# A change to a kernel

A Trainium2 kernel in Tile for eight cores. Each change is traced through the code before it is run; then its result is given, and at the end why.

## The inputs

From the reference program:

~~~python
D_MODEL = 1024
BATCH = 1
SEQ = 256
DEPTH = 1
HEAD_DIM = 64
N_ATTN_HEADS = (D_MODEL // 2) // HEAD_DIM
ATTN_WIDTH = N_ATTN_HEADS * HEAD_DIM
MOBA_BLOCK = 256
MOBA_TOPK = 3
Q_CHUNK = 128
SGU_WIDTH = D_MODEL // 2
N_SGU_GROUPS = 8
SGU_GROUP_DIM = SGU_WIDTH // N_SGU_GROUPS
SGU_CHUNK = 128
D_FF = 4 * D_MODEL
N_MOD = 6
IN_WIDTH = 3 * ATTN_WIDTH + 2 * SGU_WIDTH + 2 * D_MODEL
EPS = 1e-6
kernel_name = "hybrid_moba_gmlp_adaln_block"
_first_inputs = setup_float32
_narrow_inputs = setup_float32
_drawn_inputs = setup_float32
def setup_float32(seed: int = 0) -> dict:
    key = jax.random.key(0)
    ks = jax.random.split(key, 16)
    f32 = jnp.float32
    nrm = lambda k, shape, s: jax.random.normal(k, shape, f32) * s
    return {
        "x": nrm(ks[0], (BATCH, SEQ, D_MODEL), 1.0),
        "c": nrm(ks[1], (BATCH, D_MODEL), 1.0),
        "w_ada": nrm(ks[2], (DEPTH, D_MODEL, N_MOD * D_MODEL), 0.5 * D_MODEL ** -0.5),
        "b_ada": nrm(ks[3], (DEPTH, N_MOD * D_MODEL), 0.01),
        "g_mix": 1.0 + nrm(ks[4], (DEPTH, D_MODEL), 0.01),
        "w_in": nrm(ks[5], (DEPTH, D_MODEL, IN_WIDTH), D_MODEL ** -0.5),
        "w_proj_attn": nrm(ks[6], (DEPTH, ATTN_WIDTH, D_MODEL), ATTN_WIDTH ** -0.5),
        "g_sgu": 1.0 + nrm(ks[7], (DEPTH, SGU_WIDTH), 0.01),
        "w_sgu": nrm(ks[8], (DEPTH, N_SGU_GROUPS, SGU_CHUNK, SGU_CHUNK), SGU_CHUNK ** -0.5),
        "b_sgu": 1.0 + nrm(ks[9], (DEPTH, N_SGU_GROUPS, SGU_CHUNK), 0.01),
        "w_proj_sgu": nrm(ks[10], (DEPTH, SGU_WIDTH, D_MODEL), SGU_WIDTH ** -0.5),
        "w_out": nrm(ks[11], (DEPTH, D_MODEL, D_MODEL), D_MODEL ** -0.5),
        "g_ffn": 1.0 + nrm(ks[12], (DEPTH, D_MODEL), 0.01),
        "w_ff1": nrm(ks[13], (DEPTH, D_MODEL, D_FF), D_MODEL ** -0.5),
        "w_ff2": nrm(ks[14], (DEPTH, D_FF, D_MODEL), D_FF ** -0.5),
        "g_final": 1.0 + nrm(ks[15], (D_MODEL,), 0.01),
    }
def setup_float32(seed=0):
    import zlib
    import numpy as np
    out = dict(_first_inputs(seed))
    spreads = {}
    factors = {'b_ada': 3.749, 'g_mix': 8.0, 'g_sgu': 8.0, 'b_sgu': 8.0, 'g_ffn': 8.0, 'g_final': 5.676}
    for name, (base, spread) in spreads.items():
        noise = np.random.default_rng([zlib.crc32(name.encode()), seed]).standard_normal(out[name].shape)
        drawn = base * np.exp(spread * noise) if base else spread * noise
        out[name] = jnp.asarray(drawn.astype(out[name].dtype))
    for name, factor in factors.items():
        out[name] = (out[name] * factor).astype(out[name].dtype)
    return out
def setup_float32(seed=0):
    out = dict(_narrow_inputs(seed))
    wider = {'g_sgu': 10.09, 'b_sgu': 7.06, 'g_ffn': 6.21, 'g_final': 6.26}
    for name, times in wider.items():
        mean = out[name].mean()
        out[name] = (mean + times * (out[name] - mean)).astype(out[name].dtype)
    return out
def setup_float32(seed=0):
    import zlib
    import numpy as np
    out = dict(_drawn_inputs(seed))
    spreads = {}
    factors = {}
    for name, (base, spread) in spreads.items():
        noise = np.random.default_rng([zlib.crc32(name.encode()), seed]).standard_normal(out[name].shape)
        drawn = base * np.exp(spread * noise) if base else spread * noise
        out[name] = jnp.asarray(drawn.astype(out[name].dtype))
    for name, factor in factors.items():
        out[name] = (out[name] * factor).astype(out[name].dtype)
    return out
def setup_inputs():
    return {k: jnp.asarray(v).astype(jnp.bfloat16) for k, v in setup_float32(0).items()}
~~~

## The kernel

This version passes the check below.

~~~python
from concourse import mybir, bass
bf = mybir.dt.bfloat16
f32 = mybir.dt.float32
ACT = mybir.ActivationFunctionType
OP = mybir.AluOpType
AX = mybir.AxisListType
ALL = ("core_a", "core_b", "hbm")
EPS = 1e-6
def input_shard_spec():
    return {
        "c": (None, ALL),
        "w_ada": (None, ALL, None),
        "w_proj_attn": (None, None, ALL),
        "w_proj_sgu": (None, None, ALL),
        "w_out": (None, None, ALL),
        "g_sgu": (None, ALL),
        "w_sgu": (None, ALL, None, None),
        "b_sgu": (None, ALL, None),
        "w_ff1": (None, None, ALL),
        "w_ff2": (None, ALL, None),
        "g_final": (ALL,),
    }
def kernel(tc, ins, outs):
    nc = tc.nc
    with tc.sbuf_pool(name="sb", bufs=1) as sb, tc.psum_pool(name="ps", bufs=1) as pp, tc.manual_schedule():
        body(tc, nc, sb, pp, ins, outs)
def body(tc, nc, sb, pp, ins, outs):
    def T(name, shape, dt=bf):
        return sb.tile(shape, dt, name=name)
    def P(bank, shape, dt=f32, name=None):
        return pp.tile(shape, dt, tag=f"b{bank}", name=name or f"ps{nc.next_id()}")
    cT = T("cT", [128, 1])
    stk = T("stk", [48, 128])
    stg = [T(f"stg{h}", [8, 128]) for h in "ab"]
    ada0 = T("ada0", [128, 2048])
    ada1 = T("ada1", [128, 4096])
    x = T("x", [128, 2, 1024])
    wa = T("wa", [128, 8, 5, 64])
    wg = T("wg", [128, 2, 8, 128])
    wsg = T("wsg", [128, 128])
    bsg = T("bsg", [1, 128])
    gsg = T("gsg", [128, 1])
    gfb = T("gfb", [128, 128])
    wpa = T("wpa", [128, 4, 128])
    wps = T("wps", [128, 4, 128])
    wo = T("wo", [128, 8, 128])
    wf1 = T("wf1", [128, 8, 512])
    wf2 = T("wf2", [128, 4, 1024])
    e0 = T("e0", [128, 8, 16], f32)
    e0b = T("e0b", [128, 8, 8], f32)
    e0c = T("e0c", [128, 8, 3], f32)
    e0d = T("e0d", [128, 8, 1], f32)
    e1 = T("e1", [128, 8, 2], f32)
    e2o = T("e2o", [128, 4, 256])
    e2s = T("e2s", [128, 4, 256])
    tok = [(0, 64), (64, 128), (128, 256)]
    TW = [64, 64, 128]
    e3 = [T(f"e3{p}", [128, 8, TW[p]]) for p in range(3)]
    e4 = [T(f"e4{p}", [128, 8, TW[p] + 2 * (p == 1)]) for p in range(3)]
    s4 = T("s4", [8, 256])
    parts = [(0, 128), (128, 192), (192, 256)]
    W = [b - a for a, b in parts]
    e5 = [T(f"e5{p}", [128, 8, W[p]]) for p in range(3)]
    e6 = [T(f"e6{p}", [W[p], 8, 128]) for p in range(3)]
    s6 = [T(f"s6{p}", [W[p], 8, 1], f32) for p in range(3)]
    bufs = [e0, e0b, e0c, e0d, e1, e2o, e2s, *e3, *e4, s4, *e5, *e6, *s6]
    d = ins
    w = d["w_in"][0]
    SYNC = mybir.DependencyInfo(mybir.DependencyClass.Sync, mybir.DependencyReason.DATA)
    paced = []
    L = {}
    G = {}
    def load(name, out, in_, lag=4):
        i = nc.sync.dma_start(out=out, in_=in_)
        if lag:
            tc.add_manual_dep(i.ins, paced[-lag].ins.name, SYNC, reason="pace")
        paced.append(i)
        L[name] = i
    nc.scalar.dma_start(out=ada0[:, 0:1024], in_=d["w_ada"][0, :, 0:1024])
    nc.scalar.preload_act_table(ACT.Tanh)
    nc.sync.dma_start(out=cT[:], in_=d["c"][0].rearrange("(p o) -> p o", o=1))
    nc.sync.dma_start(out=ada0[:, 1024:2048], in_=d["w_ada"][0, :, 1024:2048])
    nc.sync.dma_start(out=stk[:], in_=d["b_ada"][0].rearrange("(m p) -> m p", p=128))
    for j in range(2):
        load("x", x[:, j], d["x"][0, j * 128:(j + 1) * 128], lag=0)
    pid = nc.sync.partition_id()
    pid_pe = nc.tensor.partition_id()
    off = {"u": 1536, "vs": 2048, "q": 0, "k": 512, "v": 1024}
    for s, nm in enumerate(("u", "vs", "q", "k", "v")):
        if nm == "v":
            load("wsg", wsg[:], d["w_sgu"][0, 0])
        load(nm, wa[:, :, s, :], w[:, bass.ds(pid * 64 + off[nm], 64)].rearrange("(k p) n -> p k n", p=128), lag=(0, 0, 4, 4, 5)[s])
    for i in range(2):
        for h in range(2):
            load("wg", wg[:, i, 4 * h:4 * h + 4], w[512 * h:512 * h + 512, bass.ds(pid * 128 + 2560 + 1024 * i, 128)].rearrange("(k p) n -> p k n", p=128), lag=5)
    load("wpa", wpa[:], d["w_proj_attn"][0].rearrange("(p j) n -> p j n", j=4), lag=0)
    load("wps", wps[:], d["w_proj_sgu"][0].rearrange("(p j) n -> p j n", j=4), lag=0)
    for i, (a, b) in enumerate(((0, 512), (512, 1536), (1536, 2560), (2560, 3072))):
        if i == 3:
            nc.sync.dma_start(out=gfb[:], in_=d["g_final"][:].partition_broadcast(128))
        load(f"ada{i}", ada1[:, a:b], d["w_ada"][0, :, 2048 + a:2048 + b], lag=0)
    for i in range(2):
        load(f"wo{i}", wo[:, 4 * i:4 * i + 4], d["w_out"][0].rearrange("(p k) n -> p k n", k=8)[:, 4 * i:4 * i + 4], lag=0)
    for i in range(3):
        load(f"wf1{i}", wf1[:, i], d["w_ff1"][0, 128 * i:128 * i + 128], lag=0)
    for i in range(3, 8):
        load(f"wf1{i}", wf1[:, i], d["w_ff1"][0, 128 * i:128 * i + 128], lag=0)
    for i in range(4):
        load(f"wf2{i}", wf2[:, i], d["w_ff2"][0, 128 * i:128 * i + 128], lag=0 if i == 0 else 4)
    load("ada4", ada1[:, 3072:4096], d["w_ada"][0, :, 5120:6144])
    ident = T("ident", [128, 128])
    nc.vector.memset(ident[:], 0.0)
    wz = T("wz", [128, 512])
    nc.vector.memset(wz[:], 0.0)
    cm = T("cm", [128, 128])
    nc.vector.memset(cm[:], 0.0)
    eps = T("eps", [128, 1], f32)
    nc.vector.memset(eps[:], EPS)
    ones = T("ones", [128, 1])
    nc.vector.memset(ones[:], 1.0)
    orow = T("orow", [1, 64])
    nc.vector.memset(orow[:], 1.0)
    mhalf = T("mhalf", [128, 2], f32)
    nc.vector.memset(mhalf[:], -0.5)
    avg8 = T("avg8", [8, 128])
    nc.vector.memset(avg8[:], 1.0 / 1024)
    nc.gpsimd.affine_select(out=ident[:], in_=ident[:], compare_op=OP.not_equal, fill=1.0, base=0,
                            pattern=[[-1, 128]], channel_multiplier=1)
    warm_ps = P(0, [128, 512], name="warm")
    def warm(n, N=512):
        for _ in range(n):
            nc.tensor.matmul(warm_ps[:, 0:N], wz[:, 0:128], wz[:, 0:N], start=True, stop=True)
    with tc.collective(replica_groups=[list(range(8))], shared_outs=[b[:] for b in bufs], sems=len(bufs)) as cc:
        def xchg(buf, src, dst=None, **kw):
            i = [k for k, b in enumerate(bufs) if b is buf][0]
            inc = cc.remote_dma_broadcast_einops(buf[:] if dst is None else dst, src, remote_sem=cc.sems[i], **kw)
            cc.wait_inc(cc.sems[i], inc, acquire=[buf[:]])
        nc.gpsimd.dma_start(out=stg[0][:], in_=d["g_mix"][0].rearrange("(m p) -> m p", p=128))
        nc.gpsimd.dma_start(out=stg[1][:], in_=d["g_ffn"][0].rearrange("(m p) -> m p", p=128))
        nc.gpsimd.dma_start(out=bsg[:], in_=d["b_sgu"][0])
        nc.gpsimd.dma_start(out=gsg[64:128], in_=d["g_sgu"][0].rearrange("(p o) -> p o", o=1))
        cf = T("cf", [128, 1], f32)
        th = T("th", [128, 1], f32)
        ca = T("ca", [128, 1])
        nc.scalar.activation(th[:], cT[:], ACT.Tanh, scale=0.5)
        nc.scalar.preload_act_table(ACT.Sqrt)
        nc.vector.tensor_scalar(cf[:], cT[:], 0.5, None, OP.mult)
        nc.vector.scalar_tensor_tensor(ca[:], th[:], 1.0, cf[:], OP.add, OP.mult)
        id8 = T("id8", [48, 48])
        nc.vector.tensor_scalar(id8[:], ident[0:48, 0:48], 0.125, None, OP.mult)
        nc.vector.tensor_scalar(id8[:, 16:24], ident[0:48, 16:24], 1.0 / 16, None, OP.mult)
        warm(6)
        pm = P(5, [128, 16])
        for j in range(16):
            G[f'pma{j}'] = nc.tensor.matmul(pm[:, j:j + 1], ada0[:, j * 128:(j + 1) * 128], ca[:], start=j == 0, stop=False, skip_group_check=True)
        nc.tensor.matmul(pm[:], stk[:], id8[:, 0:16], start=False, stop=True, skip_group_check=True)
        psT = P(6, [128, 48])
        nc.tensor.matmul(psT[:], stk[:], id8[:], start=True, stop=True)
        m0 = T("m0", [128, 16], f32)
        G['m0'] = nc.vector.tensor_copy(m0[:], pm[:])
        xchg(e0, m0[:], repeat="R p f -> S p R f")
        nc.gpsimd.affine_select(out=cm[:], in_=cm[:], compare_op=OP.is_ge, fill=-1e30, base=0,
                                pattern=[[-1, 128]], channel_multiplier=1)
        junk = T("junk", [128, 2, 1024])
        ss = T("ss", [128, 2, 2], f32)
        sa = T("sa", [128, 2], f32)
        r1 = T("r1", [128, 2], f32)
        st8 = T("st8", [128, 48], f32)
        gm = T("gm", [128, 16], f32)
        nc.vector.memset(ss[:], 0.0)
        psG = P(7, [128, 16], bf)
        nc.scalar.activation(junk[:, 0, 0:512], x[:, 0, 0:512], ACT.Square, scale=1.0 / 32, accum_out=ss[:, 0, 0:1])
        nc.scalar.activation(junk[:, 1], x[:, 1], ACT.Square, scale=1.0 / 32, accum_out=ss[:, 0, 1:2])
        mod1 = T("mod1", [128, 16], f32)
        A1 = T("A1", [128, 8], f32)
        nc.vector.scalar_tensor_tensor(junk[:, 0, 512:1024], x[:, 0, 512:1024], 1.0 / 1024, x[:, 0, 512:1024], OP.mult, OP.mult, accum_out=ss[:, 1, 0:1])
        nc.vector.tensor_copy(st8[:], psT[:])
        xb = [P(1, [128, 3, 256], bf), P(2, [128, 3, 256], bf), P(3, [128, 2, 256], bf)]
        xT = [xb[0][:, 0], xb[0][:, 1], xb[0][:, 2], xb[1][:, 0], xb[2][:, 0], xb[2][:, 1], xb[1][:, 1], xb[1][:, 2]]
        korder = (0, 1, 3, 2, 4, 6, 5, 7)
        for j in range(2):
            for k in (0, 1, 2, 3, 6, 4, 5, 7):
                nc.tensor.transpose(xT[k][:, j * 128:(j + 1) * 128], x[:, j, k * 128:(k + 1) * 128], ident[:])
            if j == 0:
                for h in range(2):
                    nc.tensor.transpose(psG[:, 8 * h:8 * h + 8], stg[h][:], ident[0:8, 0:8])
        nc.vector.tensor_reduce(mod1[:], e0[:].rearrange("p r m -> p m r"), AX.X, OP.add)
        nc.vector.tensor_copy(gm[:], psG[:])
        nc.vector.scalar_tensor_tensor(A1[:], mod1[:, 8:16], 1.0, gm[:, 0:8], OP.add, OP.mult)
        hT = T("hT", [128, 8, 258])
        nc.gpsimd.tensor_copy(hT[:, :, 256], mod1[:, 0:8])
        warm(1, 256)
        r1h = T("r1h", [128, 2])
        r1b = T("r1b", [128, 256], f32)
        pr1 = P(6, [128, 2, 128])
        nc.vector.scalar_tensor_tensor(sa[:], ss[:, 0], EPS, ss[:, 1], OP.add, OP.add)
        nc.scalar.activation(sa[:], sa[:], ACT.Sqrt)
        for i, k in enumerate((0, 1, 2, 4, 5)):
            if i == 2:
                nc.vector.reciprocal(r1[:], sa[:])
                nc.gpsimd.tensor_copy(r1h[:], r1[:])
            nc.vector.tensor_scalar(hT[:, k, 0:256], xT[k], A1[:, k:k + 1], None, OP.mult)
        for k in (3, 6, 7):
            nc.scalar.activation(hT[:, k, 0:256], xT[k], ACT.Copy, scale=A1[:, k:k + 1])
        nc.scalar.preload_act_table(ACT.Gelu_apprx_tanh)
        dgg = T("dgg", [128, 64])
        gsf = T("gsf", [128, 1], f32)
        nc.gpsimd.tensor_copy(gsf[64:128], gsg[64:128])
        nc.gpsimd.tensor_scalar(dgg[64:128], ident[64:128, 64:128], gsf[64:128], None, OP.mult)
        wsm = T("wsm", [128, 128])
        nc.gpsimd.affine_select(out=wsm[:], in_=wsg[:], compare_op=OP.is_ge, fill=0.0, base=0,
                                pattern=[[-1, 128]], channel_multiplier=1)
        puv = P(5, [128, 257])
        pqk = P(7, [128, 257])
        pw = P(6, [128, 128], bf)
        def proj(acc, s0, s1, i):
            nc.tensor.matmul(acc[:], wa[:, korder[i], s0:s1, :].rearrange("p a b -> p (a b)"), hT[:, korder[i], 0:acc.shape[1]], start=i == 0, stop=i == 7, skip_group_check=True)
        guv = T("guv", [128, 256])
        uT = guv[0:64]
        vsT = guv[64:128]
        buv = T("buv", [128, 1], f32)
        zuv = T("zuv", [128, 256], f32)
        sq1 = T("sq1", [128, 256])
        qT = T("qT", [64, 256])
        kT = T("kT", [64, 256])
        bqh = T("bqh", [64, 1])
        wcT = T("wcT", [128, 128])
        for i in range(8):
            proj(puv, 0, 2, i)
            if i == 3:
                for j in range(2):
                    nc.tensor.matmul(pr1[:, j], r1h[:, j:j + 1].to_broadcast([128, 128]), ident[:], start=True, stop=True)
                nc.vector.tensor_copy(r1b[:], pr1[:].rearrange("p a b -> p (a b)"))
        nc.vector.tensor_copy(buv[:], puv[:, 256:257])
        nc.vector.tensor_tensor(zuv[:], puv[:, 0:256], r1b[:], OP.mult)
        nc.scalar.activation(guv[:], zuv[:], ACT.Gelu_apprx_tanh, bias=buv[:])
        S = [P(3, [128, 128]), P(2, [128, 256])]
        nc.tensor.matmul(S[1][:, 128:256], ident[:], cm[:], start=True, stop=False, skip_group_check=True)
        nc.tensor.matmul(S[0][:], ident[:], cm[:], start=True, stop=False, skip_group_check=True)
        for i in range(8):
            proj(pqk, 2, 4, i)
        nc.tensor.transpose(pw[:], wsm[:], ident[:])
        nc.scalar.preload_act_table_set("exp_and_others")
        nc.vector.tensor_tensor(kT[:], pqk[64:128, 0:256], r1b[64:128], OP.mult)
        for j in (1, 0):
            qs = slice(j * 128, (j + 1) * 128)
            nc.vector.scalar_tensor_tensor(qT[:, qs], pqk[0:64, qs], 0.125, r1b[0:64, qs], OP.mult, OP.mult)
            if j:
                nc.vector.tensor_scalar(bqh[:], pqk[0:64, 256:257], 0.125, None, OP.mult)
        G['sq1'] = nc.gpsimd.tensor_tensor(sq1[64:128], vsT[:], vsT[:], OP.mult)
        pvs = P(4, [128, 2])
        pvt = P(5, [128, 2, 64])
        vss = T("vss", [128, 2], f32)
        for j in range(2):
            nc.tensor.matmul(pvs[:, j:j + 1], sq1[64:128, j * 128:(j + 1) * 128], ones[64:128], start=True, stop=True)
        G['vss'] = nc.vector.tensor_scalar(vss[:], pvs[:], 1.0 / 512, EPS / 8, OP.mult, OP.add)
        xchg(e1, vss[:], repeat="R p f -> S p R f")
        nc.tensor.matmul(S[1][:], qT[:, 128:256], kT[:], start=False, stop=False, skip_group_check=True)
        nc.tensor.matmul(S[1][:], bqh[:].to_broadcast([64, 128]), kT[:], start=False, stop=True, skip_group_check=True)
        nc.tensor.matmul(S[0][:], bqh[:].to_broadcast([64, 128]), kT[:, 0:128], start=False, stop=False, skip_group_check=True)
        nc.tensor.matmul(S[0][:], qT[:, 0:128], kT[:, 0:128], start=False, stop=True, skip_group_check=True)
        for j in range(2):
            nc.tensor.matmul(pvt[:, j], vsT[:, j * 128:(j + 1) * 128], dgg[64:128], start=True, stop=True)
        nm = T("nm", [128, 2], f32)
        sm = T("sm", [128, 2], f32)
        Pr = T("Pr", [128, 384])
        sl = [slice(0, 128), slice(128, 384)]
        for j in (1, 0):
            nc.vector.tensor_reduce(nm[:, j:j + 1], S[j][:], AX.X, OP.max, negate=True)
            nc.scalar.activation(Pr[:, sl[j]], S[j][:], ACT.Exp, bias=nm[:, j:j + 1], accum_out=sm[:, j:j + 1])
        pv = P(7, [128, 2, 64])
        pbv = P(1, [128, 64])
        for k in range(8):
            nc.tensor.matmul(pbv[:], hT[:, k, 256:257].to_broadcast([128, 128]), wa[:, k, 4, :], start=k == 0, stop=k == 7)
        for j in range(2):
            for k in range(8):
                nc.tensor.matmul(pv[:, j], hT[:, k, j * 128:(j + 1) * 128], wa[:, k, 4, :], start=k == 0, stop=k == 7)
        vsum = T("vsum", [128, 2], f32)
        rv = T("rv", [128, 2], f32)
        vn = T("vn", [128, 2, 64])
        v = T("v", [128, 2, 64])
        bvb = T("bvb", [128, 64], f32)
        ri = T("ri", [128, 2])
        nc.vector.tensor_copy(bvb[:], pbv[:])
        nc.vector.tensor_reduce(vsum[:], e1[:].rearrange("p r j -> p j r"), AX.X, OP.add)
        nc.gpsimd.tensor_tensor(rv[:], vsum[:], mhalf[:], OP.pow)
        for j in range(2):
            nc.vector.scalar_tensor_tensor(v[:, j], pv[:, j], r1[:, j:j + 1], bvb[:], OP.mult, OP.add)
        with nc.allow_low_precision("row scale"):
            nc.vector.reciprocal(ri[:], sm[:])
        pg = [P(1, [128, 257]), P(4, [128, 257])]
        zg = T("zg", [128, 2, 256], f32)
        bg = T("bg", [128, 2], f32)
        tg = [T(f"tg{i}", [128, 256], f32) for i in range(2)]
        def gate(i, lo, hi):
            for k in range(lo, hi):
                nc.tensor.matmul(pg[i][:], wg[:, i, k], hT[:, k, 0:257], start=k == 0, stop=k == 7)
        def gact(i):
            nc.vector.tensor_scalar(bg[:, i:i + 1], pg[i][:, 256:257], 0.5, None, OP.mult)
            nc.vector.tensor_tensor(zg[:, i], pg[i][:, 0:256], r1b[:], OP.mult)
            nc.scalar.activation(tg[i][:], zg[:, i], ACT.Tanh, scale=0.5, bias=bg[:, i:i + 1])
        pPT = [P(3, [128, 128], bf), P(2, [128, 256], bf)]
        PT = [T(f"PT{j}", [128, 128 + 128 * j]) for j in range(2)]
        pz = P(6, [64, 2, 128])
        for j in range(2):
            nc.tensor.transpose(pPT[1][:, j * 128:(j + 1) * 128], Pr[:, (j + 1) * 128:(j + 2) * 128], ident[:])
        nc.tensor.transpose(pPT[0][:], Pr[:, 0:128], ident[:])
        nc.scalar.copy(PT[1][:], pPT[1][:])
        nc.vector.tensor_copy(PT[0][:], pPT[0][:])
        G['wcT'] = nc.vector.tensor_copy(wcT[:], pw[:])
        for j in range(2):
            nc.scalar.activation(vn[:, j], pvt[:, j], ACT.Copy, scale=rv[:, j:j + 1])
        po = P(7, [64, 256])
        pd = P(4, [64, 256])
        for j in range(2):
            nc.tensor.matmul(pd[:, j * 128:(j + 1) * 128], ri[:, j:j + 1].to_broadcast([128, 64]), ident[:], start=True, stop=True)
        rd = T("rd", [64, 256], f32)
        nc.vector.tensor_copy(rd[:], pd[:])
        nc.tensor.matmul(po[:, 128:256], v[:, 0], PT[1][:, 0:128], start=True, stop=False)
        nc.tensor.matmul(po[:, 128:256], v[:, 1], PT[1][:, 128:256], start=False, stop=True)
        nc.tensor.matmul(po[:, 0:128], v[:, 0], PT[0][:], start=True, stop=True)
        nc.tensor.matmul(pz[:], orow[:], bsg[:].unsqueeze(1).to_broadcast([1, 2, 128]), start=True, stop=False, skip_group_check=True)
        for j in range(2):
            nc.tensor.matmul(pz[:, j], vn[:, j], wcT[:], start=False, stop=j == 1, skip_group_check=True)
        oT = T("oT", [64, 256])
        G['oT'] = nc.vector.tensor_tensor(oT[:], po[:], rd[:], OP.mult)
        xchg(e2o, oT[:], repeat="R (p j) t -> S (R p) j t", sizes={"j": 4})
        gate(0, 0, 8)
        gate(1, 0, 8)
        sT = T("sT", [64, 256])
        G['sT'] = nc.vector.tensor_tensor(sT[:], pz[:].rearrange("p a b -> p (a b)"), uT[:], OP.mult)
        xchg(e2s, sT[:], repeat="R (p j) t -> S (R p) j t", sizes={"j": 4})
        gact(0)
        mc = T("mc", [128, 8, 3], f32)
        nc.vector.tensor_scalar(mc[:, :, 2], gm[:, 8:16], 0.125, None, OP.mult)
        nc.vector.tensor_scalar(bg[:, 1:2], pg[1][:, 256:257], 0.5, None, OP.mult)
        for hs in (slice(0, 128), slice(128, 256)):
            nc.vector.tensor_tensor(zg[:, 1, hs], pg[1][:, hs], r1b[:, hs], OP.mult)
            nc.scalar.activation(tg[1][:, hs], zg[:, 1, hs], ACT.Tanh, scale=0.5, bias=bg[:, 1:2])
        ya = P(2, [128, 256])
        ys = [P(3, [128, 128]), P(6, [128, 128])]
        ta = [T(f"ta{h}", [128, 128], f32) for h in "ab"]
        tb = [T(f"tb{p}", [128, TW[p]], f32) for p in range(3)]
        mg = [T(f"mg{p}", [128, TW[p]]) for p in range(3)]
        for j in range(4):
            nc.tensor.matmul(ya[:], wpa[:, j], e2o[:, j], start=j == 0, stop=j == 3)
        for h in range(2):
            for j in range(4):
                nc.tensor.matmul(ys[h][:], wps[:, j], e2s[:, j, h * 128:(h + 1) * 128], start=j == 0, stop=j == 3)
        pm1 = P(5, [128, 3, 8])
        for j in range(24):
            G[f'pm1{j}'] = nc.tensor.matmul(pm1[:, j // 8, j % 8:j % 8 + 1], ada1[:, j * 128:(j + 1) * 128], ca[:], start=True, stop=True)
        mb = T("mb", [128, 8], f32)
        stv = st8[:, 16:48].rearrange("p (m k) -> p m k", k=8)
        nc.scalar.preload_act_table_set("natural_log_exp_and_others")
        pxo = P(7, [128, 2, 128], bf)
        for j in range(2):
            nc.tensor.transpose(pxo[:, j], x[:, j, bass.ds(pid_pe * 128, 128)], ident[:])
        xoT = T("xoT", [128, 256], f32)
        nc.scalar.copy(xoT[:], pxo[:].rearrange("p a b -> p (a b)"))
        own = T("own", [128, 3], f32)
        g1A = T("g1A", [128, 1], f32)
        A2 = T("A2", [128, 1], f32)
        xoA = T("xoA", [128, 256], f32)
        Dg = T("Dg", [128, 128])
        def latemod():
            nc.vector.tensor_reduce(own[:], e0c[:].rearrange("p r m -> p m r"), AX.X, OP.add)
            nc.scalar.activation(A2[:], own[:, 1:2], ACT.Identity, bias=own[:, 2:3], scale=own[:, 2:3])
            G['g1A'] = nc.scalar.activation(g1A[:], own[:, 0:1], ACT.Copy, scale=A2[:])
            nc.scalar.activation(xoA[:, 0:128], xoT[:, 0:128], ACT.Copy, scale=A2[:])
            nc.scalar.activation(xoA[:, 128:256], xoT[:, 128:256], ACT.Copy, scale=A2[:])
        def lo(p):
            return slice(tok[p][0] - p // 2 * 128, tok[p][1] - p // 2 * 128)
        def taf(h):
            hs = slice(h * 128, (h + 1) * 128)
            nc.vector.scalar_tensor_tensor(ta[h][:], tg[0][:, hs], 1.0, ya[:, hs], OP.add, OP.mult)
        def tbf(p):
            nc.vector.scalar_tensor_tensor(tb[p][:], tg[1][:, slice(*tok[p])], 1.0, ys[p // 2][:, lo(p)], OP.add, OP.mult)
        def mgf(p):
            G[f'mg{p}'] = nc.vector.tensor_tensor(mg[p][:], ta[p // 2][:, lo(p)], tb[p][:], OP.add)
            xchg(e3[p], mg[p][:], repeat="R (p k) t -> S (R p) k t", sizes={"k": 8})
        taf(0)
        tbf(0)
        tbf(1)
        mgf(0)
        mgf(1)
        nc.vector.scalar_tensor_tensor(mc[:, :, 0], pm1[:, 0], 0.5, stv[:, 0], OP.mult, OP.add)
        nc.vector.tensor_tensor(mc[:, :, 1], pm1[:, 2], stv[:, 2], OP.add)
        xchg(e0c, mc[:], rearrange="R p S f -> S p R f")
        taf(1)
        tbf(2)
        mgf(2)
        nc.vector.tensor_tensor(mb[:], pm1[:, 1], stv[:, 1], OP.add)
        xchg(e0b, mb[:], repeat="R p f -> S p R f")
        latemod()
        warm(6)
        sh2f = T("sh2f", [128, 8], f32)
        nc.vector.tensor_reduce(sh2f[:], e0b[:].rearrange("p r m -> p m r"), AX.X, OP.add)
        nc.scalar.copy(e4[1][:, :, 64], sh2f[:])
        x2 = [T(f"x2{h}", [128, 128], f32) for h in "ab"]
        x2g = [T(f"x2g{p}", [128, TW[p]]) for p in range(3)]
        sq2 = [T(f"sq2{h}", [128, 128]) for h in "ab"]
        ssr = T("ssr", [1, 256])
        pss = P(6, [1, 256])
        px2 = [P(5, [128, 64]), P(3, [128, 64]), P(7, [128, 128])]
        for p in range(3):
            for k in range(8):
                nc.tensor.matmul(px2[p][:], wo[:, k], e3[p][:, k], start=k == 0, stop=k == 7)
            G[f'x2g{p}'] = nc.vector.scalar_tensor_tensor(x2g[p][:], px2[p][:], g1A[:], xoA[:, tok[p][0]:tok[p][1]], OP.mult, OP.add)
            xchg(e4[p], x2g[p][:], dst=e4[p][:, :, 0:TW[p]], repeat="R p t -> S p R t")
            nc.vector.scalar_tensor_tensor(x2[p // 2][:, lo(p)], px2[p][:], own[:, 0:1], xoT[:, slice(*tok[p])], OP.mult, OP.add)
        lnb = T("lnb", [128, 256], f32)
        rb = T("rb", [128, 256], f32)
        b1 = T("b1", [128, 4], f32)
        aT = [T(f"aT{h}", [128, 4, 128]) for h in "ab"]
        prb = P(7, [128, 256])
        fbank = [[P(1, [128, 2, 129]), P(2, [128, 2, 129])], [P(3, [128, 2, 128]), P(4, [128, 2, 128])]]
        z = T("z", [128, 8, 128])
        rl = T("rl", [128, 8, 128])
        fcol = [(0, 64), (64, 129), (0, 128)]
        def ff1(p, k0, k1):
            f = fbank[p // 2]
            for k in range(k0, k1):
                for m in range(4):
                    nc.tensor.matmul(f[m // 2][:, m % 2, fcol[p][0]:fcol[p][1]], wf1[:, k, m * 128:(m + 1) * 128], e4[p][:, k, 0:fcol[p][1] - fcol[p][0]],
                                     start=k == 0 and m % 2 == 0 and p != 1, stop=k == 7 and m % 2 == 1 and p != 0, skip_group_check=True)
        XG = [P(0, [128, 128]), P(5, [64, 128])]
        xhi = T("xhi", [128, 2, 128])
        def residual(p):
            nc.tensor.matmul(XG[p][:], xhi[:].rearrange("p a b -> p (a b)")[:, parts[p][0]:parts[p][1]], ident[:], start=True, stop=False)
        for h in range(2):
            nc.scalar.activation(sq2[h][:], x2[h][:], ACT.Square)
            if h == 0:
                nc.scalar.copy(xhi[:, h], x2[h][:])
        for a in ((0, 0, 4), 'ss0', 'ss1'):
            if a == "res":
                residual(0)
            elif a in ("ss0", "ss1"):
                h = int(a[2])
                G[f'pss{h}'] = nc.tensor.matmul(pss[:, h * 128:(h + 1) * 128], ones[:], sq2[h][:], start=True, stop=True)
            else:
                ff1(*a)
        G['ssr'] = nc.scalar.copy(ssr[:], pss[:])
        for i, nm in (('vs', 'pma11'), ('wpa', 'sq1'), ('ada3', 'oT'), ('wf12', 'mg2'), ('wf14', 'x2g0'), ('wf16', 'x2g2'), ('wf20', 'pss1')):
            tc.add_manual_dep(L[i].ins, G[nm].ins.name, SYNC, reason="exchange first")
        xchg(s4, ssr[:], repeat="R p t -> S (R p) t")
        nc.gpsimd.tensor_copy(xhi[:, 1], x2[1][:])
        def bcast():
            nc.tensor.matmul(prb[:], avg8[:], s4[:], start=True, stop=True)
            nc.scalar.activation(lnb[:], prb[:], ACT.Ln, bias=eps[:])
            nc.scalar.activation(rb[:], lnb[:], ACT.Exp, scale=-0.5)
        def act(h):
            for m in range(5):
                if m < 4:
                    nc.vector.tensor_tensor(z[:, 4 * h + m], fbank[h][m // 2][:, m % 2, 0:128], rb[:, h * 128:(h + 1) * 128], OP.mult)
                    if m % 2:
                        nc.scalar.activation(rl[:, 4 * h + m], z[:, 4 * h + m], ACT.Relu, bias=b1[:, m:m + 1])
                        nc.gpsimd.tensor_tensor(aT[h][:, m], rl[:, 4 * h + m], rl[:, 4 * h + m], OP.mult)
                if m > 0 and m % 2:
                    q = 4 * h + m - 1
                    nc.vector.tensor_scalar(rl[:, q], z[:, q], b1[:, m - 1:m], 0.0, OP.add, OP.max)
                    nc.scalar.activation(aT[h][:, m - 1], rl[:, q], ACT.Square)
        for a in ((1, 0, 4), (0, 4, 6), (1, 4, 6), (2, 0, 2), 'bc', (2, 2, 3), (0, 6, 8), (1, 6, 8)):
            bcast() if a == "bc" else residual(0) if a == "res" else ff1(*a)
        for m in range(2):
            nc.scalar.copy(b1[:, 2 * m:2 * m + 2], fbank[0][m][:, :, 128])
        pm2 = P(2, [128, 8])
        md = T("md", [128, 8, 1], f32)
        gate2 = T("gate2", [128, 1], f32)
        for a in ((2, 3, 8), 'res'):
            residual(0) if a == "res" else ff1(*a)
        act(0)
        act(1)
        py = [[P(6, [128, 4, 128]), P(7, [128, 4, 128])], [P(1, [128, 4, 64]), P(3, [128, 4, 64])]]
        yo = [T(f"yo{p}", [128, 8, W[p]]) for p in range(3)]
        for k in range(4):
            for c in range(8):
                nc.tensor.matmul(py[0][c // 4][:, c % 4], wf2[:, k, c * 128:(c + 1) * 128], aT[0][:, k], start=k == 0 and c % 4 == 0, stop=k == 3 and c % 4 == 3, skip_group_check=True)
        for j in range(8):
            nc.tensor.matmul(pm2[:, j:j + 1], ada1[:, 3072 + j * 128:3072 + (j + 1) * 128], ca[:], start=True, stop=True)
        nc.vector.tensor_tensor(md[:, :, 0], pm2[:], stv[:, 3], OP.add)
        xchg(e0d, md[:], rearrange="R p S f -> S p R f")
        nc.vector.tensor_copy(yo[0][:, 0:4], py[0][0][:])
        nc.scalar.copy(yo[0][:, 4:8], py[0][1][:])
        xchg(e5[0], yo[0][:], rearrange="R p S t -> S p R t")
        py.append([P(2, [128, 4, 64]), P(4, [128, 2, 64]), P(6, [128, 1, 64]), P(7, [128, 1, 64])])
        for p in (1, 2):
            for c in range(8):
                for k in range(4):
                    o = py[p][c // 4][:, c % 4] if c < 4 or p == 1 else py[2][1][:, c - 4] if c < 6 else py[2][c - 4][:, 0]
                    nc.tensor.matmul(o, wf2[:, k, c * 128:(c + 1) * 128], aT[1][:, k, (p - 1) * 64:p * 64], start=k == 0, stop=k == 3)
            if p == 1:
                nc.vector.tensor_copy(yo[1][:, 0:4], py[1][0][:])
                nc.scalar.copy(yo[1][:, 4:8], py[1][1][:])
                nc.vector.tensor_reduce(gate2[:], e0d[:].rearrange("p r m -> p m r"), AX.X, OP.add)
                nc.vector.tensor_scalar(Dg[:], ident[:], gate2[:], None, OP.mult)
            else:
                nc.vector.tensor_copy(yo[2][:, 0:4], py[2][0][:])
                nc.scalar.copy(yo[2][:, 4:6], py[2][1][:])
                nc.vector.tensor_copy(yo[2][:, 6:7], py[2][2][:])
                nc.scalar.copy(yo[2][:, 7:8], py[2][3][:])
            xchg(e5[p], yo[p][:], rearrange="R p S t -> S p R t")
        m6 = [T(f"m6{p}", [W[p], 128]) for p in range(3)]
        m6s = [T(f"m6s{p}", [W[p], 1], f32) for p in range(3)]
        sq3 = [T(f"sq3{p}", [W[p], 128]) for p in range(3)]
        fs = [T(f"fs{p}", [W[p], 1], f32) for p in range(3)]
        rf = [T(f"rf{p}", [W[p], 1], f32) for p in range(3)]
        ot = [T(f"ot{p}", [W[p], 1024]) for p in range(3)]
        def total(p):
            nc.vector.tensor_reduce(fs[p][:], s6[p][:].rearrange("p r j -> p j r"), AX.X, OP.add)
        def norm(p):
            nc.scalar.activation(rf[p][:], fs[p][:], ACT.Ln, bias=eps[0:W[p]], scale=1.0 / 1024)
            nc.scalar.activation(rf[p][:], rf[p][:], ACT.Exp, scale=-0.5)
        XG.append(P(3, [64, 128]))
        for p in range(3):
            if p:
                residual(p)
            for r in range(8):
                nc.tensor.matmul(XG[p][:], e5[p][:, r], Dg[:], start=False, stop=r == 7)
            nc.scalar.activation(sq3[p][:], XG[p][:], ACT.Square, accum_out=m6s[p][:])
            nc.vector.tensor_tensor(m6[p][:], XG[p][:], gfb[0:W[p]], OP.mult)
            xchg(s6[p], m6s[p][:], repeat="R p j -> S p R j")
            xchg(e6[p], m6[p][:], repeat="R p n -> S p R n")
            if p == 1:
                total(0)
        def scale(p):
            nc.vector.tensor_scalar(ot[p][:], e6[p][:].rearrange("p r n -> p (r n)"), rf[p][:], None, OP.mult)
        norm(0)
        total(1)
        norm(1)
        scale(0)
        total(2)
        norm(2)
        scale(1)
        scale(2)
    for p in range(3):
        (nc.sync if p != 1 else nc.scalar).dma_start(out=outs[0][0, parts[p][0]:parts[p][1], :], in_=ot[p][:])
~~~

## The check

Each version is built for the chip and then run in the instruction-level simulator with its race detector on. The run must end, and the outputs must be finite and agree with the reference within bounds. A version can fail by a data race, a semaphore race, a deadlock, NaN or inf, wrong values, a read of memory that it has not written, or a refusal by the build. The simulator fills memory that was never written with NaN and refuses most reads of bytes that still belong to an earlier tile. Tile gives a tile its slot at its first write; tiles of one tag take their slots in the order in which the code first writes them, while other ready work may be reordered; a deadlock over slots is found when the kernel is built.

## Change 1, to the kernel above

~~~diff
--- before.py
+++ after.py
@@ -95,16 +95,14 @@
             load("wg", wg[:, i, 4 * h:4 * h + 4], w[512 * h:512 * h + 512, bass.ds(pid * 128 + 2560 + 1024 * i, 128)].rearrange("(k p) n -> p k n", p=128), lag=5)
     load("wpa", wpa[:], d["w_proj_attn"][0].rearrange("(p j) n -> p j n", j=4), lag=0)
     load("wps", wps[:], d["w_proj_sgu"][0].rearrange("(p j) n -> p j n", j=4), lag=0)
-    for i, (a, b) in enumerate(((0, 512), (512, 1536), (1536, 2560), (2560, 3072))):
-        if i == 3:
-            nc.sync.dma_start(out=gfb[:], in_=d["g_final"][:].partition_broadcast(128))
-        load(f"ada{i}", ada1[:, a:b], d["w_ada"][0, :, 2048 + a:2048 + b], lag=0)
+    for i, (a, b) in enumerate(((0, 512), (512, 1024), (2048, 3072), (1024, 1536), (1536, 2048))):
+        load(f"adm{i}", ada1[:, a:b], d["w_ada"][0, :, 2048 + a:2048 + b], lag=0)
     for i in range(2):
         load(f"wo{i}", wo[:, 4 * i:4 * i + 4], d["w_out"][0].rearrange("(p k) n -> p k n", k=8)[:, 4 * i:4 * i + 4], lag=0)
-    for i in range(3):
+    for i in range(8):
         load(f"wf1{i}", wf1[:, i], d["w_ff1"][0, 128 * i:128 * i + 128], lag=0)
-    for i in range(3, 8):
-        load(f"wf1{i}", wf1[:, i], d["w_ff1"][0, 128 * i:128 * i + 128], lag=0)
+        if i == 0:
+            nc.sync.dma_start(out=gfb[:], in_=d["g_final"][:].partition_broadcast(128))
     for i in range(4):
         load(f"wf2{i}", wf2[:, i], d["w_ff2"][0, 128 * i:128 * i + 128], lag=0 if i == 0 else 4)
     load("ada4", ada1[:, 3072:4096], d["w_ada"][0, :, 5120:6144])
@@ -268,27 +266,7 @@
         for j in (1, 0):
             nc.vector.tensor_reduce(nm[:, j:j + 1], S[j][:], AX.X, OP.max, negate=True)
             nc.scalar.activation(Pr[:, sl[j]], S[j][:], ACT.Exp, bias=nm[:, j:j + 1], accum_out=sm[:, j:j + 1])
-        pv = P(7, [128, 2, 64])
-        pbv = P(1, [128, 64])
-        for k in range(8):
-            nc.tensor.matmul(pbv[:], hT[:, k, 256:257].to_broadcast([128, 128]), wa[:, k, 4, :], start=k == 0, stop=k == 7)
-        for j in range(2):
-            for k in range(8):
-                nc.tensor.matmul(pv[:, j], hT[:, k, j * 128:(j + 1) * 128], wa[:, k, 4, :], start=k == 0, stop=k == 7)
-        vsum = T("vsum", [128, 2], f32)
-        rv = T("rv", [128, 2], f32)
-        vn = T("vn", [128, 2, 64])
-        v = T("v", [128, 2, 64])
-        bvb = T("bvb", [128, 64], f32)
-        ri = T("ri", [128, 2])
-        nc.vector.tensor_copy(bvb[:], pbv[:])
-        nc.vector.tensor_reduce(vsum[:], e1[:].rearrange("p r j -> p j r"), AX.X, OP.add)
-        nc.gpsimd.tensor_tensor(rv[:], vsum[:], mhalf[:], OP.pow)
-        for j in range(2):
-            nc.vector.scalar_tensor_tensor(v[:, j], pv[:, j], r1[:, j:j + 1], bvb[:], OP.mult, OP.add)
-        with nc.allow_low_precision("row scale"):
-            nc.vector.reciprocal(ri[:], sm[:])
-        pg = [P(1, [128, 257]), P(4, [128, 257])]
+        pg = [P(1, [128, 257])]
         zg = T("zg", [128, 2, 256], f32)
         bg = T("bg", [128, 2], f32)
         tg = [T(f"tg{i}", [128, 256], f32) for i in range(2)]
@@ -299,12 +277,34 @@
             nc.vector.tensor_scalar(bg[:, i:i + 1], pg[i][:, 256:257], 0.5, None, OP.mult)
             nc.vector.tensor_tensor(zg[:, i], pg[i][:, 0:256], r1b[:], OP.mult)
             nc.scalar.activation(tg[i][:], zg[:, i], ACT.Tanh, scale=0.5, bias=bg[:, i:i + 1])
+        pv = P(7, [128, 2, 64])
+        pbv = P(4, [128, 64])
+        for k in range(8):
+            nc.tensor.matmul(pbv[:], hT[:, k, 256:257].to_broadcast([128, 128]), wa[:, k, 4, :], start=k == 0, stop=k == 7)
+        for j in range(2):
+            for k in range(8):
+                nc.tensor.matmul(pv[:, j], hT[:, k, j * 128:(j + 1) * 128], wa[:, k, 4, :], start=k == 0, stop=k == 7)
+        gate(0, 0, 2)
+        vsum = T("vsum", [128, 2], f32)
+        rv = T("rv", [128, 2], f32)
+        vn = T("vn", [128, 2, 64])
+        v = T("v", [128, 2, 64])
+        bvb = T("bvb", [128, 64], f32)
+        ri = T("ri", [128, 2])
+        nc.vector.tensor_copy(bvb[:], pbv[:])
+        nc.vector.tensor_reduce(vsum[:], e1[:].rearrange("p r j -> p j r"), AX.X, OP.add)
+        nc.gpsimd.tensor_tensor(rv[:], vsum[:], mhalf[:], OP.pow)
+        for j in range(2):
+            nc.vector.scalar_tensor_tensor(v[:, j], pv[:, j], r1[:, j:j + 1], bvb[:], OP.mult, OP.add)
+        with nc.allow_low_precision("row scale"):
+            nc.vector.reciprocal(ri[:], sm[:])
         pPT = [P(3, [128, 128], bf), P(2, [128, 256], bf)]
         PT = [T(f"PT{j}", [128, 128 + 128 * j]) for j in range(2)]
         pz = P(6, [64, 2, 128])
         for j in range(2):
             nc.tensor.transpose(pPT[1][:, j * 128:(j + 1) * 128], Pr[:, (j + 1) * 128:(j + 2) * 128], ident[:])
         nc.tensor.transpose(pPT[0][:], Pr[:, 0:128], ident[:])
+        gate(0, 2, 4)
         nc.scalar.copy(PT[1][:], pPT[1][:])
         nc.vector.tensor_copy(PT[0][:], pPT[0][:])
         G['wcT'] = nc.vector.tensor_copy(wcT[:], pw[:])
@@ -325,14 +325,33 @@
         oT = T("oT", [64, 256])
         G['oT'] = nc.vector.tensor_tensor(oT[:], po[:], rd[:], OP.mult)
         xchg(e2o, oT[:], repeat="R (p j) t -> S (R p) j t", sizes={"j": 4})
-        gate(0, 0, 8)
-        gate(1, 0, 8)
+        gate(0, 4, 8)
+        pxo = P(7, [128, 2, 128], bf)
+        for j in range(2):
+            nc.tensor.transpose(pxo[:, j], x[:, j, bass.ds(pid_pe * 128, 128)], ident[:])
+        pg.append(P(4, [128, 257]))
+        gate(1, 0, 2)
+        pm1 = P(5, [128, 3, 8])
+        def mod(m):
+            for j in range(8):
+                c = (8 * m + j) * 128
+                G[f'pm1{8 * m + j}'] = nc.tensor.matmul(pm1[:, m, j:j + 1], ada1[:, c:c + 128], ca[:], start=True, stop=True)
+        mod(0)
+        mod(2)
+        gate(1, 2, 8)
+        xoT = T("xoT", [128, 256], f32)
+        nc.scalar.copy(xoT[:], pxo[:].rearrange("p a b -> p (a b)"))
         sT = T("sT", [64, 256])
         G['sT'] = nc.vector.tensor_tensor(sT[:], pz[:].rearrange("p a b -> p (a b)"), uT[:], OP.mult)
         xchg(e2s, sT[:], repeat="R (p j) t -> S (R p) j t", sizes={"j": 4})
+        mb = T("mb", [128, 8], f32)
+        mc = T("mc", [128, 8, 3], f32)
+        stv = st8[:, 16:48].rearrange("p (m k) -> p m k", k=8)
+        nc.vector.tensor_scalar(mc[:, :, 2], gm[:, 8:16], 0.125, None, OP.mult)
         gact(0)
-        mc = T("mc", [128, 8, 3], f32)
-        nc.vector.tensor_scalar(mc[:, :, 2], gm[:, 8:16], 0.125, None, OP.mult)
+        nc.vector.scalar_tensor_tensor(mc[:, :, 0], pm1[:, 0], 0.5, stv[:, 0], OP.mult, OP.add)
+        nc.vector.tensor_tensor(mc[:, :, 1], pm1[:, 2], stv[:, 2], OP.add)
+        xchg(e0c, mc[:], rearrange="R p S f -> S p R f")
         nc.vector.tensor_scalar(bg[:, 1:2], pg[1][:, 256:257], 0.5, None, OP.mult)
         for hs in (slice(0, 128), slice(128, 256)):
             nc.vector.tensor_tensor(zg[:, 1, hs], pg[1][:, hs], r1b[:, hs], OP.mult)
@@ -347,17 +366,8 @@
         for h in range(2):
             for j in range(4):
                 nc.tensor.matmul(ys[h][:], wps[:, j], e2s[:, j, h * 128:(h + 1) * 128], start=j == 0, stop=j == 3)
-        pm1 = P(5, [128, 3, 8])
-        for j in range(24):
-            G[f'pm1{j}'] = nc.tensor.matmul(pm1[:, j // 8, j % 8:j % 8 + 1], ada1[:, j * 128:(j + 1) * 128], ca[:], start=True, stop=True)
-        mb = T("mb", [128, 8], f32)
-        stv = st8[:, 16:48].rearrange("p (m k) -> p m k", k=8)
+        mod(1)
         nc.scalar.preload_act_table_set("natural_log_exp_and_others")
-        pxo = P(7, [128, 2, 128], bf)
-        for j in range(2):
-            nc.tensor.transpose(pxo[:, j], x[:, j, bass.ds(pid_pe * 128, 128)], ident[:])
-        xoT = T("xoT", [128, 256], f32)
-        nc.scalar.copy(xoT[:], pxo[:].rearrange("p a b -> p (a b)"))
         own = T("own", [128, 3], f32)
         g1A = T("g1A", [128, 1], f32)
         A2 = T("A2", [128, 1], f32)
@@ -365,8 +375,8 @@
         Dg = T("Dg", [128, 128])
         def latemod():
             nc.vector.tensor_reduce(own[:], e0c[:].rearrange("p r m -> p m r"), AX.X, OP.add)
-            nc.scalar.activation(A2[:], own[:, 1:2], ACT.Identity, bias=own[:, 2:3], scale=own[:, 2:3])
-            G['g1A'] = nc.scalar.activation(g1A[:], own[:, 0:1], ACT.Copy, scale=A2[:])
+            nc.vector.scalar_tensor_tensor(A2[:], own[:, 1:2], 1.0, own[:, 2:3], OP.add, OP.mult)
+            G['g1A'] = nc.vector.tensor_scalar(g1A[:], own[:, 0:1], A2[:], None, OP.mult)
             nc.scalar.activation(xoA[:, 0:128], xoT[:, 0:128], ACT.Copy, scale=A2[:])
             nc.scalar.activation(xoA[:, 128:256], xoT[:, 128:256], ACT.Copy, scale=A2[:])
         def lo(p):
@@ -384,19 +394,14 @@
         tbf(1)
         mgf(0)
         mgf(1)
-        nc.vector.scalar_tensor_tensor(mc[:, :, 0], pm1[:, 0], 0.5, stv[:, 0], OP.mult, OP.add)
-        nc.vector.tensor_tensor(mc[:, :, 1], pm1[:, 2], stv[:, 2], OP.add)
-        xchg(e0c, mc[:], rearrange="R p S f -> S p R f")
         taf(1)
         tbf(2)
+        latemod()
         mgf(2)
         nc.vector.tensor_tensor(mb[:], pm1[:, 1], stv[:, 1], OP.add)
         xchg(e0b, mb[:], repeat="R p f -> S p R f")
-        latemod()
         warm(6)
         sh2f = T("sh2f", [128, 8], f32)
-        nc.vector.tensor_reduce(sh2f[:], e0b[:].rearrange("p r m -> p m r"), AX.X, OP.add)
-        nc.scalar.copy(e4[1][:, :, 64], sh2f[:])
         x2 = [T(f"x2{h}", [128, 128], f32) for h in "ab"]
         x2g = [T(f"x2g{p}", [128, TW[p]]) for p in range(3)]
         sq2 = [T(f"sq2{h}", [128, 128]) for h in "ab"]
@@ -409,6 +414,9 @@
             G[f'x2g{p}'] = nc.vector.scalar_tensor_tensor(x2g[p][:], px2[p][:], g1A[:], xoA[:, tok[p][0]:tok[p][1]], OP.mult, OP.add)
             xchg(e4[p], x2g[p][:], dst=e4[p][:, :, 0:TW[p]], repeat="R p t -> S p R t")
             nc.vector.scalar_tensor_tensor(x2[p // 2][:, lo(p)], px2[p][:], own[:, 0:1], xoT[:, slice(*tok[p])], OP.mult, OP.add)
+            if p == 1:
+                nc.vector.tensor_reduce(sh2f[:], e0b[:].rearrange("p r m -> p m r"), AX.X, OP.add)
+                nc.scalar.copy(e4[1][:, :, 64], sh2f[:])
         lnb = T("lnb", [128, 256], f32)
         rb = T("rb", [128, 256], f32)
         b1 = T("b1", [128, 4], f32)
@@ -432,7 +440,7 @@
             nc.scalar.activation(sq2[h][:], x2[h][:], ACT.Square)
             if h == 0:
                 nc.scalar.copy(xhi[:, h], x2[h][:])
-        for a in ((0, 0, 4), 'ss0', 'ss1'):
+        for a in ((0, 0, 2), (1, 0, 2), (0, 2, 3), (1, 2, 3), 'ss0', 'ss1'):
             if a == "res":
                 residual(0)
             elif a in ("ss0", "ss1"):
@@ -441,7 +449,7 @@
             else:
                 ff1(*a)
         G['ssr'] = nc.scalar.copy(ssr[:], pss[:])
-        for i, nm in (('vs', 'pma11'), ('wpa', 'sq1'), ('ada3', 'oT'), ('wf12', 'mg2'), ('wf14', 'x2g0'), ('wf16', 'x2g2'), ('wf20', 'pss1')):
+        for i, nm in (('vs', 'pma11'), ('wpa', 'sq1'), ('adm4', 'oT'), ('wf11', 'mg2'), ('wf12', 'x2g0'), ('wf15', 'x2g2'), ('wf20', 'pss1')):
             tc.add_manual_dep(L[i].ins, G[nm].ins.name, SYNC, reason="exchange first")
         xchg(s4, ssr[:], repeat="R p t -> S (R p) t")
         nc.gpsimd.tensor_copy(xhi[:, 1], x2[1][:])
@@ -460,14 +468,14 @@
                     q = 4 * h + m - 1
                     nc.vector.tensor_scalar(rl[:, q], z[:, q], b1[:, m - 1:m], 0.0, OP.add, OP.max)
                     nc.scalar.activation(aT[h][:, m - 1], rl[:, q], ACT.Square)
-        for a in ((1, 0, 4), (0, 4, 6), (1, 4, 6), (2, 0, 2), 'bc', (2, 2, 3), (0, 6, 8), (1, 6, 8)):
+        for a in ((2, 0, 3), (0, 3, 4), (1, 3, 4), (0, 4, 5), (1, 4, 5), 'bc', (0, 5, 6), (1, 5, 6), (2, 3, 4), (0, 6, 8), (1, 6, 8)):
             bcast() if a == "bc" else residual(0) if a == "res" else ff1(*a)
         for m in range(2):
             nc.scalar.copy(b1[:, 2 * m:2 * m + 2], fbank[0][m][:, :, 128])
         pm2 = P(2, [128, 8])
         md = T("md", [128, 8, 1], f32)
         gate2 = T("gate2", [128, 1], f32)
-        for a in ((2, 3, 8), 'res'):
+        for a in ((2, 4, 8), 'res'):
             residual(0) if a == "res" else ff1(*a)
         act(0)
         act(1)
~~~

### Trace

1. Hunks in order.
- Loads: `ada0..3` become `adm0..4` with column spans (0,512), (512,1024), (2048,3072), (1024,1536), (1536,2048). `gfb` moves behind `wf10`.
- `pv`/`pbv` block moves; `pbv` goes from bank 1 to bank 4. `pg` starts as one tile in bank 1, and `gate(0, …)` is cut into 0-2, 2-4, 4-8.
- `pxo` (bank 7) and `xoT` move up. `pg[1]` (bank 4) is appended late. `pm1` (bank 5) is filled by `mod(0)`, `mod(2)`, later `mod(1)`.
- `mc`, `mb`, `stv` and the `e0c` exchange move before the second gate's Tanh.
- `A2` and `g1A` move to Vector. `latemod()` moves before `mgf(2)`.
- `sh2f` and the write of `e4[1][:, :, 64]` move inside the `px2` loop at p == 1.
- `ff1` slices are reordered. Manual dependencies get new names.

2. Load coverage. The spans cover 0-512, 512-1024, 1024-1536, 1536-2048 and 2048-3072, with source `2048 + a:2048 + b`. `mod(m)` reads `c = (8 * m + j) * 128`: m=0 gives 0..1023, m=2 gives 2048..3071, m=1 gives 1024..2047. The last column block of m=1 starts at 15*128 = 1920 and ends at 2048. `load("ada4", …)` still fills 3072-4096. Every byte read has a writer.

3. Can the pacing edges lock the Sync queue? That queue issues in order.
- `wpa` waits for `sq1`, which needs only the u/vs projections, whose loads come earlier.
- `adm4` waits for `oT`. `oT` needs q, k, v and, through PE order, `gate(0,0,2)` and `gate(0,2,4)`, hence `wg`. All `wg` loads precede `wpa`. It also needs `wsg` and the `e1` exchange, neither held by later loads.
- `wf11` waits for `mg2`. On Vector, `latemod()` now stands before `mgf(2)` and needs `e0c`, so `mc`, so `mod(0)` and `mod(2)`, which read `adm0..2`, queued before `adm4`. PE reaches `mod(1)`, needing `adm4`, only after `oT`'s matmuls.
- `wf12` waits for `x2g0`, which needs `wo0`, `wo1`, queued before `wf10`.
- `wf15` waits for `x2g2`. On Vector the `sh2f` reduce precedes it, needing `e0b`, hence `mb`, hence `mod(1)`; `adm3` and `adm4` are issued by then. PE has no `ff1` before the third `px2` group.
- `wf20` waits for `pss1`. PE before it runs `(0,0,2), (1,0,2), (0,2,3), (1,2,3)`, reading `wf10..wf12` only, while `wf13`, `wf14` are ahead of `wf15`. No cycle appears.
- The lag edges: `wf21` takes `paced[-4]` = `wf15`, an earlier load. `gfb` sits before `wf11` and is read only at the end.

4. Bank 1 slots: `xb[0]`, `pg[0]`, `fbank[0][0]`, `py[1][0]`. `xb[0]` is last read by the `hT` scalings, far before `gate(0,0,2)`. The group opens at k=0 and closes at k=7 in `gate(0,4,8)`; nothing else writes bank 1 in between, and the Trainium skill's PSUM page limits a start's clearing to the bank it writes. `gact(0)` reads it after, before `ff1`.

5. Bank 4 slots: `pvs`, `pbv`, `pd`, `pg[1]`, `fbank[1][1]`, and the last `py`. `pvs` is read by `vss` before `pbv` is written; `pbv` by `bvb` before `pd`; `pd` by `rd` before `gate(1,0,2)`. `pg[1]` is last read in the `for hs` loop, well before `ff1(2,0,3)`. The Python index is also sound: `pg.append(P(4, …))` precedes `gate(1,0,2)`, and earlier calls use only `pg[0]`.

6. Bank 7: `pqk`, `pv`, `po`, `pxo`, `px2[2]`, `prb`. The `pxo` transposes wait for `oT` to read `po`; `oT` precedes them and needs only `po` and `rd`. `nc.scalar.copy(xoT[:], …)` reads `pxo` before `px2[2]`. This Copy sits before the table switch, and the activation page says copy is in every set.

7. Bank 5, the delicate one: `pvt`, `pm1`, `px2[0]`. `pvt` is read by the `vn` activations, written before `mod(0)`. Then `mc[:, :, 0]` and `mc[:, :, 1]` read `pm1[:, 0]` and `pm1[:, 2]` on Vector while PE later writes `pm1[:, 1]` in `mod(1)`. Is that a bank collision on disjoint columns? The PSUM page says such a pair raises an error if unsynchronised. However, both are accesses to one tile, and Tile serialises a same-bank pair of two engines within a tensor, so `mod(1)` waits for both `mc` reads. Those reads need only `mod(0)`, `mod(2)` and earlier Vector work: `sT` needs `pz`, `gact(0)` needs `pg[0]`, all ahead on PE. Order without a cycle. `start=True` on each column clears bits, not data, and no column accumulates, so columns of 0 and 2 survive.

8. `mc` completeness. Field 2 is written before `gact(0)`, fields 0 and 1 after it, and `xchg(e0c, mc[:], …)` follows all three. `stv` is defined before use, and `st8` was filled early. The exchange order is the same on every core: e2o, e2s, e0c, e3[0], e3[1], e3[2], e0b, e4. Each send depends only on earlier exchanges, so even in-order waits make progress. Each buffer keeps its own semaphore.

9. Arithmetic of `latemod`. Before: `own1*own2 + own2`. After: `(own1 + 1) * own2`, the same. `g1A = own0 * A2`; its scalar is an SBUF fp32 [128,1], legal for Vector, and the dependency gets Tile's wait. `xoA` is written before `x2g0` reads it.

10. `e4[1][:, :, 64]` is now written after `xchg(e4[1], …)`, whose wait says `acquire=[buf[:]]`. Can remote data race with or erase it? Remote writes go to `dst=e4[p][:, :, 0:TW[p]]`, columns 0-63; the copy writes column 64. The acquire names the whole tile, so the copy is ordered after it. It needs all cores' `x2g1`, sent before the `sh2f` reduce. `ff1(1,0,2)` reads columns 0-64 later in code, after both. Column 65 is never read. This closes by disjoint columns plus the acquire.

11. `ff1` coverage: p=0: 0-2, 2-3, 3-4, 4-5, 5-6, 6-8. p=1: the same. p=2: 0-3, 3-4, 4-8. Each k runs once. `start` fires at p=0, k=0, m=0 and m=2, the first writes of banks 1 and 2; p=1's k=0 follows with bits clear in its columns and overwrites. The last is p=1, k=7, with stop. For p=2, banks 3 and 4 start at k=0; `px2[1]` in bank 3 has been read. `bcast` touches bank 7 after `px2[2]` was read, and `s4` needs `pss`, earlier on PE. The `b1` copies follow `(1,6,8)`.

12. Weighing: no fault was met. The riskiest new access is the Vector read of `pm1[:, 0]`/`pm1[:, 2]` with `mod(1)` still to write that bank; the single tile `pm1 = P(5, [128, 3, 8])` makes Tile order them. Second is the late column write into `e4[1]`, closed by `acquire=[buf[:]]`. The forecast is that the check is passed; what remains uncertain is the unseen exchange code.

Verdict before the run: it passes the check (chance of passing: 88 in 100).

### Result

The version passed the check.

## Why change 1 passed

A near version deadlocked:

~~~text
concourse.bass_interp.DeadlockException: Deadlock detected!
Tile ps401_402 (needed by I-493, InstMatmult from kernel.py::275) is waiting for a slot of tag 'b0' of pool 'ps' (bufs=1); all of that tag's slots are held by warm_206.
If the tiles on a line above must be live at the same time, raise bufs= for their tag or give some of them another tag.
Core 0, ins I-175, InstDMACopy from kernel.py::74 deadlocked waiting for instruction I-596, InstTensorTensor from kernel.py::389 to complete in instruction I-175
Core 0, ins I-176, InstDMACopy from kernel.py::74 deadlocked waiting for instruction I-633, InstTensorScalarPtr from kernel.py::413 to complete in instruction I-176
[cut]
~~~

From that version to this one:

~~~diff
--- before.py
+++ after.py
@@ -247,6 +247,6 @@
                 nc.vector.tensor_scalar(bqh[:], pqk[0:64, 256:257], 0.125, None, OP.mult)
         G['sq1'] = nc.gpsimd.tensor_tensor(sq1[64:128], vsT[:], vsT[:], OP.mult)
-        pvs = P(5, [128, 2])
-        pvt = P(4, [128, 2, 64])
+        pvs = P(4, [128, 2])
+        pvt = P(5, [128, 2, 64])
         vss = T("vss", [128, 2], f32)
         for j in range(2):
@@ -267,5 +267,5 @@
             nc.vector.tensor_reduce(nm[:, j:j + 1], S[j][:], AX.X, OP.max, negate=True)
             nc.scalar.activation(Pr[:, sl[j]], S[j][:], ACT.Exp, bias=nm[:, j:j + 1], accum_out=sm[:, j:j + 1])
-        pg = [P(1, [128, 257]), P(0, [128, 257])]
+        pg = [P(1, [128, 257])]
         zg = T("zg", [128, 2, 256], f32)
         bg = T("bg", [128, 2], f32)
@@ -279,5 +279,5 @@
             nc.scalar.activation(tg[i][:], zg[:, i], ACT.Tanh, scale=0.5, bias=bg[:, i:i + 1])
         pv = P(7, [128, 2, 64])
-        pbv = P(5, [128, 64])
+        pbv = P(4, [128, 64])
         for k in range(8):
             nc.tensor.matmul(pbv[:], hT[:, k, 256:257].to_broadcast([128, 128]), wa[:, k, 4, :], start=k == 0, stop=k == 7)
@@ -312,5 +312,5 @@
             nc.scalar.activation(vn[:, j], pvt[:, j], ACT.Copy, scale=rv[:, j:j + 1])
         po = P(7, [64, 256])
-        pd = P(5, [64, 256])
+        pd = P(4, [64, 256])
         for j in range(2):
             nc.tensor.matmul(pd[:, j * 128:(j + 1) * 128], ri[:, j:j + 1].to_broadcast([128, 64]), ident[:], start=True, stop=True)
@@ -330,4 +330,5 @@
         for j in range(2):
             nc.tensor.transpose(pxo[:, j], x[:, j, bass.ds(pid_pe * 128, 128)], ident[:])
+        pg.append(P(4, [128, 257]))
         gate(1, 0, 2)
         pm1 = P(5, [128, 3, 8])
~~~

The second gate's accumulator is the riskiest placement. Pool `pp` has `bufs=1`, so a bank's slot passes on only after every accessor of its present tile. In the near version `pg = [P(1, [128, 257]), P(0, [128, 257])]` put `pg[1]` under tag `b0`, which `warm_ps` holds. `warm_ps` is written again by the `warm(6)` that stands after the `e0b` exchange, later in the code than `gate(1, 0, 2)`. The gate's first matmul waits for that slot, and the release waits for warm matmuls behind it on the same tensor queue.

The message says so: `ps401_402`, needed by the matmult I-493, waits for `b0`, "held by warm_206". Counted from the hunk headers, line 275 of the near version is the matmul in `gate`, and the only tile under `b0` that it writes is `pg[1]`. Line 74 is the `dma_start` in `load`, and lines 389 and 413 write `mg` and `x2g`, so I-175 and I-176 are the loads `wf11` and `wf12`, held by their edges on `mg2` and `x2g0`.

Here `pg.append(P(4, [128, 257]))` takes bank 4. Its previous tile is last used by `nc.vector.tensor_copy(rd[:], pd[:])`, which precedes `oT` and so `gate(1, 0, 2)`. Bank 0's next tile, `XG[0]`, is first written by `residual(0)`, after the last `warm(6)`.

That a slot is released only after all accessors of its tile is Tile's rule, and the message agrees with it; the queue order is read from the code.

The trace in hindsight. The forecast was right. Step 5 decided it: it lists bank 4's tiles in order and places the read of `pd` before `gate(1,0,2)`. Bank 0 and `warm_ps` were not examined, though no line of this change touches them.

Step 3, "needs only the u/vs projections", is false: `sq1` also needs `r1b` through `zuv`, and on Pool it follows `wsm`, which reads `wsg`. Those inputs are loaded before `wpa`, so the conclusion stands.

Step 6's bank 7 list leaves out `psG`, `py[0][1]` and `py[2][3]`. Step 7's bank 5 list leaves out `pm`, `puv` and `XG[1]`.

The pass settles, for the simulator, the doubt left in step 12 about the unseen exchange code. The chip was not run.

To carry over. When a PSUM tile is moved to another single-buffer bank tag, check that every use of the tag's current holder, later warm-up matmuls included, comes before the new tile's first write.
